# A change to a kernel

A Trainium2 kernel in raw Bass. Each change is traced through the code before it is run; then its result is given, and at the end why.

## The inputs

From the reference program:

~~~python
D_MODEL = 1024
BATCH = 1
SEQ = 1024
DEPTH = 2
GRID_W = 64
CTX_LEN = 256
MIX_WIDTH = D_MODEL
F_GROUPS = 4
F_CH = MIX_WIDTH // 2 // F_GROUPS
F_WIDTH = F_GROUPS * F_CH
H_DIFF = 4
DH = MIX_WIDTH // 2 // H_DIFF // 2
DV = 2 * DH
QK_WIDTH = H_DIFF * 2 * DH
ATT_WIDTH = H_DIFF * DV
F0 = 0
Q0 = F0 + F_WIDTH
K0 = Q0 + QK_WIDTH
V0 = K0 + QK_WIDTH
G0 = V0 + ATT_WIDTH
EVEN_IN = G0 + MIX_WIDTH
CONV_WIDTH = MIX_WIDTH
CONV_K = 3
ODD_IN = 4 * CONV_WIDTH
N_EVEN = (DEPTH + 1) // 2
N_ODD = DEPTH // 2
ROPE_BASE = 10000.0
Q_BLOCK = 128
EPS = 1e-6
ATTN_SCALE = DH ** -0.5
DEPTH_2 = 1
D_RG = D_MODEL
RG_BLOCK_W = 256
RG_BLOCKS = D_RG // RG_BLOCK_W
CONV_W = 4
RG_C = 8.0
HG_EXPAND = 128
HG_HEADS = D_MODEL // HG_EXPAND
HG_DK = HG_EXPAND
HG_DV = D_MODEL // HG_HEADS
HG_CHUNK = 32
F_MIN = 1e-30
D_FF = 4 * D_MODEL
NORM_EPS = 1e-6
SPLIT_SIZES = (D_RG, D_RG, HG_HEADS * HG_DK, HG_HEADS * HG_DK, HG_HEADS * HG_DV, HG_HEADS * HG_DV, D_MODEL, D_MODEL)
def setup_inputs(seed=0):
    out = dict(first_inputs(seed))
    for name, value in second_inputs(seed + 1).items():
        if name != "x":
            out[name + "_2"] = value
    return out
def setup_inputs(seed=0):
    import zlib
    import numpy as np
    out = dict(_drawn_inputs(seed))
    spreads = {}
    factors = {'even_q_norm': 8.0,
     'even_k_norm': 8.0,
     'even_lambda_q1': 8.0,
     'even_lambda_q2': 3.228,
     'even_subln': 6.681,
     'norm_mix_2': 7.257,
     'b_r_2': 45.131,
     'b_i_2': 35.306,
     'hg_norm_2': 24.88,
     'norm_mlp_2': 18.59,
     'norm_final_2': 7.419,
     'conv_b_2': 6.322}
    for name, (base, spread) in spreads.items():
        noise = np.random.default_rng([zlib.crc32(name.encode()), seed]).standard_normal(out[name].shape)
        drawn = base * np.exp(spread * noise) if base else spread * noise
        out[name] = __import__('jax').numpy.asarray(drawn.astype(out[name].dtype))
    for name, factor in factors.items():
        out[name] = (out[name] * factor).astype(out[name].dtype)
    return out
~~~

## The kernel

This version passes the check below. Parts that the changes do not touch are left out, as marked.

~~~python
import concourse.bass as bass
from concourse import mybir
import numpy as np
F32 = mybir.dt.float32
F32R = mybir.dt.float32r
I32 = mybir.dt.int32
ALU = mybir.AluOpType
ACT = mybir.ActivationFunctionType
AX = mybir.AxisListType
P = 128
D = 1024
N = 1024
NC = 256
NK = NC + N
KT = D // P
NT = N // P
GRID_W = 64
GROUPS = 4
HEADS = 4
DH = 64
# ... lines 21 to 24 left out
SCALE = DH ** -0.5
# ... lines 26 to 36 left out
    at, out = 0, {}
# ... lines 38 to 51 left out
def shape_tables():
    ident = np.eye(P, dtype=np.float32)
    ones = np.ones((P, P), np.float32)
    blocks = np.kron(np.eye(2), np.ones((64, 64))).astype(np.float32)
    basic = np.concatenate([ident, ones, blocks], axis=1)
# ... lines 57 to 65 left out
    half = DH // 2
    freqs = (np.float32(10000.0) ** (-np.arange(0, half, 2, dtype=np.float32) / np.float32(half))).astype(np.float32)
    d = np.arange(P) % DH
# ... lines 69 to 73 left out
    for lev in range(LEVELS):
        L = 1 << lev
        t = [x for x in range(P) if (x // L) % 2 == 1]
        for j, tt in enumerate(t):
# ... lines 78 to 83 left out
def build(nc, I, out_dram):
    names = {}
    def sem(name):
        if name not in names:
            names[name] = nc.alloc_semaphore(name)
        return names[name]
    base = 16512
    def at(name, offset, shape, dt=F32):
        return nc.alloc_sbuf_tensor_at(name, [P] + list(shape), dt, offset=base + offset)
    KB = 1024
# ... lines 94 to 100 left out
    ident, ones, blocks = basic[:, 0:P], basic[:, P:2 * P], basic[:, 2 * P:3 * P]
    identb = ident.rearrange("p (a t) -> p a t", a=1).to_broadcast([P, 8, P])
# ... lines 103 to 117 left out
    NLAM = Dv[:, 57:58]
# ... lines 119 to 121 left out
    x0 = y0 + 32 * KB
    t0 = x0 + 32 * KB
    Y = at("Y", y0, [KT, N])
    X = at("X", x0, [KT, N])
# ... lines 126 to 141 left out
    uf = at("uf", x0, [2, N])
    fa = at("fa", x0 + 8 * KB, [2, 2, 2, P])
    fb = at("fb", x0 + 12 * KB, [2, 2, 2, P])
    Zf = at("Zf", x0 + 16 * KB, [2, 4, 2, 2, P])
    tok = at("tok", x0 + 32 * KB, [2, 2, 4, 256])
    chan = at("chan", t0 + 34 * KB, [2 * P])
    qT = at("qT", x0, [HEADS, N])
    kT = at("kT", x0 + 16 * KB, [HEADS, NK])
    vT = at("vT", x0 + 36 * KB, [10, 4 * P])
    s0 = x0 + 56 * KB
    qsq = at("qsq", s0, [NK])
    qR = at("qR", s0 + 5 * KB, [NK])
    rope = at("rope", y0 + 16 * KB, [2, N])
    qz = at("qz", y0 + 24 * KB, [N])
# ... lines 156 to 172 stand in the diff
    sg = at("sg", t0 + 13 * KB, [N])
    cv2 = at("cv2", t0 + 17 * KB, [N])
    xp = at("xp", t0, [N + 3])
    xc = at("xc", t0 + 5 * KB, [2, N])
    xch = at("xch", t0 + 13 * KB, [2, N], F32R)
    mixg = at("mixg", t0 + 13 * KB, [2, N])
    xcl = at("xcl", t0 + 21 * KB, [2, N], F32R)
    gel = at("gel", t0 + 29 * KB, [2, N])
    ra = at("ra", t0 + 37 * KB, [2, N])
    ru = at("ru", t0 + 45 * KB, [N])
# ... lines 183 to 196 left out
    mk = [at(f"mk{lev}", off, [64], I32) for lev, off in enumerate(
# ... lines 198 to 203 left out
    PS = nc.alloc_psum_tensor("PS", [P, 4096], F32)
    def acc(s):
        return PS[:, s * 1024:(s + 1) * 1024]
    def bank(b, n=512, off=0):
        return PS[:, b * 512 + off:b * 512 + off + n]
# ... lines 209 to 237 left out
    def sp_program(sp):
        def unit_from(u, slot, dst, src):
            need = sp.snap(u + 1)
# ... lines 241 to 246 left out
        def units(phase, n_iter, cols, m):
            n = len(cols)
            with sp.Fori(1, n_iter + 1) as i:
                for j, (off, step) in enumerate(cols):
                    col = sp.snap(i * step + (off - step))
                    unit_from(i * n + (BASE[phase] + j - n), j % 2, Wraw[:, j % 2, :, :], m[:, :, bass.ds(col, P)])
# ... lines 253 to 255 left out
        for h in range(2):
            c = slice(h * 512, h * 512 + 512)
            for j in range(4):
                sp.dma_start(X[:, 2 * j:2 * j + 2, c], xk[:, 2 * j:2 * j + 2, c]).then_inc(sem(f"x_loaded{h}{j}"), 16)
# ... lines 260 to 283 left out
        with sp.Fori(0, 4) as i:
            for j, off in enumerate([0, 128, 1024, 1152, None, None, 6144, 6272]):
                u = i * 8 + (BASE["rg"] + j)
                if off is None:
                    blk = sp.snap(i * 1)
                    m = (w_r, w_i)[j - 4]
                    unit_from(u, j % 2, Wraw[:, j % 2, 0:4, :].rearrange("p (k m) c -> p k (m c)", k=2),
                              m[:, bass.ds(blk, 1), :, :].rearrange("p b k m -> p (b k) m"))
                else:
                    col = sp.snap(i * 256 + off)
                    unit_from(u, j % 2, Wraw[:, j % 2, :, :], w_in2[:, :, bass.ds(col, P)])
        with sp.Fori(0, 4) as i:
            for j in range(10):
                col = sp.snap(i * 256 + ((2048, 3072, 4096, 5120, 7168)[j % 5] + 128 * (j // 5)))
                unit_from(i * 10 + (BASE["hg"] + j), j % 2, Wraw[:, j % 2, :, :], w_in2[:, :, bass.ds(col, P)])
        units("ho", 4, [(0, 256), (128, 256)], squares["ho"])
        with sp.Fori(0, 4) as c:
            for j in range(8):
                col = sp.snap(c * 1024 + j * 128)
                unit_from(c * 16 + (BASE["mlp"] + j), j % 2, Wraw[:, j % 2, :, :], w_up[:, :, bass.ds(col, P)])
            for j in range(8):
                chunk = sp.snap(c * 1)
                unit_from(c * 16 + (BASE["mlp"] + 8 + j), j % 2, Wraw[:, j % 2, :, :],
                          w_down[:, bass.ds(chunk, 1), :, j * P:(j + 1) * P].rearrange("p c k m -> p (c k) m"))
        orow = out_dram.rearrange("b (t p) d -> p (b t) d", p=P)
        for t in range(NT):
            sp.wait_ge(sem("os_ready"), t + 1)
            sp.dma_start(orow[:, t, :], os_[:, t % 2, :]).then_inc(sem(f"stored{t % 2}"), 16)
        sp.wait_ge(sem("stored0"), 16 * (NT // 2))
        sp.wait_ge(sem("stored1"), 16 * (NT // 2))
    def pool_program(pool):
        def split(u, slot, tiles=KT):
            pool.wait_ge(hi_ready, u + 1)
            pool.tensor_tensor(Wlo[:, slot, 0:tiles, :], Wraw[:, slot, 0:tiles, :],
                               Whi[:, slot, 0:tiles, :].bitcast(F32), ALU.subtract).then_inc(lo_ready, 1)
        def splits(a, b):
            with pool.Fori(0, (b - a) // 2) as i:
                for s in range(2):
                    split(i * 2 + (a + s), (a + s) % 2)
# ... lines 323 to 344 stand in the diff
                split(i * 8 + (BASE["rg"] + j), j % 2, 4 if j in (4, 5) else KT)
        splits(BASE["hg"], UNITS)
    gate = lambda l: 24 * l + 16
    COPY, IDN, SQRT, SQUARE = ACT.Copy, ACT.Identity, ACT.Sqrt, ACT.Square
    def act_program(act):
        def split(u, slot, load, tiles=KT):
            act.wait_ge(w_loaded[slot], load)
            act.wait_ge(acc_ready, u + 1)
            act.activation(Whi[:, slot, 0:tiles, :], Wraw[:, slot, 0:tiles, :], COPY).then_inc(hi_ready, 1)
        def split_next(i, n, b, tiles=KT):
# ... lines 355 to 357 left out
        def norm(tag, src, n, tiles_hi, shift, b0, squares=True):
            for k in range(KT if squares else 0):
                act.wait_ge(sem("sq_free"), KT * NORM[tag] + k + 1)
                act.activation(sq[:, k % 2, 0:n], src[:, k, 0:n], SQUARE).then_inc(sem("sq_ready"), 1)
            act.wait_ge(sem("sq_free"), KT * (NORM[tag] + 1) + 2)
            act.activation(Rn[:, 0:n], bank(b0, n), SQRT, bias=EPSC, scale=1.0 / D).then_inc(sem("rms_root"), 1)
            if tiles_hi is None:
                return
            for k in range(KT):
                act.wait_ge(sem("scaled"), KT * NORM[tag] + k + 1)
                act.activation(tiles_hi[:, k, 0:n], tn[:, k % 2, 0:n], IDN, bias=shift(k)).then_inc(sem("norm_hi"), 1)
        def square(i, n, b, k, s, tag):
            evacuated(act, i, n, b)
            act.wait_ge(sem("sq_free"), k + (KT * NORM[tag] + 1))
            act.activation((sq2 if tag == "n4" else sq)[:, s, :], X[:, k, :], SQUARE).then_inc(sem("sq_ready"), 1)
        def split_y(tag):
            for k in range(KT):
                act.activation(Hh[:, k, :], Y[:, k, :], COPY).then_inc(sem("y_hi"), 1)
# ... lines 376 to 380 left out
        act.activation(small[:, 0:8], small[:, 0:8], ACT.Exp).then_inc(sem("lb_exp"), 1)
        act.wait_ge(sem("lam_abs"), 1)
        act.activation(small[:, 32:40], small[:, 24:32], ACT.Exp, scale=-1.0).then_inc(sem("lam_exp"), 1)
        act.wait_ge(sem("lamsum"), 1)
        act.activation(small[:, 8:10], bank(0, 2), ACT.Exp).then_inc(sem("lamexp"), 1)
        for h in range(2):
            for k in range(KT):
# ... lines 388 to 391 left out
                act.activation(xsq[:, n % 4, :], X[:, k, h * 512:h * 512 + 512], SQUARE).then_inc(sem("xsq_ready"), 1)
            act.wait_ge(sem("xsq_read"), KT * (h + 1))
            act.activation(Rx[:, h * 512:h * 512 + 512], bank(4 + h), SQRT, bias=EPSC, scale=1.0 / D).then_inc(sem("x_root"), 1)
# ... lines 395 to 397 left out
        for k in range(KT):
# ... lines 399 to 402 left out
            act.activation(tnx[:, k % 2, :], X[:, k, :], IDN, scale=A0[:, k:k + 1], bias=M[:, k, 0:1])
            act.drain()
            act.activation(Hh[:, k, :], tnx[:, k % 2, :], COPY).then_inc(sem("x_hi"), 1)
# ... lines 406 to 414 left out
        def context_root():
            act.wait_ge(sem("csq_read"), KT)
            act.activation(Rc[:, :], bank(6, NC), SQRT, bias=EPSC, scale=1.0 / D).then_inc(sem("c_root"), 1)
            act.dma_start(tok[:, :, :, :, :].rearrange("p h c a n -> p (h c a n)"), nW["token_dft"]).then_inc(sem("tok_loaded"), 16)
        def context_modulate():
            for k in range(KT):
# ... lines 421 to 423 left out
                act.activation(tnc[:, k % 2, :], Xc[:, k, :], IDN, scale=A0c[:, k:k + 1], bias=M[:, k, 1:2])
                act.drain()
                act.activation(Hch[:, k, :], tnc[:, k % 2, :], COPY).then_inc(sem("c_hi"), 1)
        def uf_out(g):
# ... lines 428 to 430 left out
            act.activation(uf[:, g % 2, :], acc(g % 2), COPY).then_inc(acc_free[g % 2], 1)
        def fold_copy(g):
            act.wait_ge(sem("chan_psum"), g + 1)
            act.activation(Zf[:, g % 2, 0:2, :, :, :].rearrange("p a h c n -> p (a h c n)"), bank(6, N), COPY).then_inc(sem("hi_copied"), 1)
        def fourier_out(g):
            act.wait_ge(sem("fourier_psum"), g + 1)
            act.activation(Y[:, g, :].rearrange("p (n a) -> p a n", a=4), bank(6, N).rearrange("p (a n) -> p a n", a=4),
                           COPY).then_inc(sem("fourier_out"), 1)
        def qk_square(c):
# ... lines 440 to 443 left out
            if c >= 4:
                act.activation(qsq[:, N:NK], bank(6, NC), SQUARE)
# ... lines 446 to 448 left out
            if c >= 4:
                act.activation(kraw[:, c % 2, N:NK], bank(6, NC), COPY).then_inc(sem("ctx_free"), 1)
            act.activation((qraw if c < 4 else kraw)[:, c % 2, 0:N], acc(u % 2), COPY).then_inc(acc_free[u % 2], 1)
        def qk_root(c):
            act.wait_ge(sem("qssq"), c + 1)
            act.wait_ge(sem("qR_free"), c + 1)
            act.activation(qR[:, 0:N], bank(4, N), SQRT, bias=EPSC, scale=1.0 / DH)
            if c >= 4:
                act.activation(qR[:, N:NK], bank(7, NC), SQRT, bias=EPSC, scale=1.0 / DH)
            act.drain().then_inc(sem("qroot"), 1)
        def v_copy(c):
# ... lines 460 to 464 left out
            act.activation(qsq[:, 0:N], acc(u % 2), COPY)
            act.activation(qsq[:, N:NK], bank(6, NC), COPY)
# ... lines 467 to 494 left out
        act.wait_ge(sem("qR_free"), 9)
        with act.Fori(0, 2) as i:
            for s in range(2):
                split_next(i, 2, BASE["g"] + s)
                got(act, i, 2, BASE["g"] + s)
                act.wait_ge(sem("sg_free"), i * 2 + (s + 1))
                act.activation((qsq, qR)[s][:, 0:N], acc(s), ACT.Silu).then_inc(acc_free[s], 1)
        with act.Fori(0, 2) as i:
            for s in range(2):
                split_next(i, 2, BASE["g"] + 4 + s)
# ... lines 505 to 530 stand in the diff
        act.dma_start(X[:, :, :].rearrange("p k n -> p (k n)"), nW["x"]).then_inc(sem("x_back"), 16)
        split_y("eo")
        with act.Fori(0, 4) as i:
            for s in range(2):
                split_next(i, 2, BASE["eo"] + s)
                square(i, 2, BASE["eo"] + s, i * 2 + s, s, "n1")
        norm("n1", X, N, Hh, lambda k: M[:, 24 + k, 0:1], 4, squares=False)
        with act.Fori(0, 8) as i:
            b = BASE["oi"]
            split_next(i, 4, b)
            got(act, i, 4, b)
            act.wait_ge(sem("cgs_free"), i + 1)
            act.activation(cgs[:, :], acc(0), COPY).then_inc(acc_free[0], 1)
# ... lines 544 to 551 left out
        with act.Fori(0, 4) as i:
# ... lines 553 to 555 left out
        norm("n2", X, N, Hh, lambda k: ZERO[:, 0:1], 4, squares=False)
        with act.Fori(0, 4) as i:
            b = BASE["rg"]
            for m in range(2):
# ... lines 560 to 562 left out
                act.activation(xp[:, 3:3 + N], acc(m), COPY).then_inc(acc_free[m], 1)
                act.wait_ge(sem("xc_ready"), i * 2 + (m + 1))
                act.activation(xch[:, m, :], xc[:, m, :], COPY).then_inc(sem("xch_ready"), 1)
# ... lines 566 to 572 left out
            act.activation(ra[:, 1, :], bank(4, N), ACT.Sigmoid, bias=P2[:, bass.ds(i * 2 + (COL2["b_r_2"] + 1), 1)]).then_inc(sem("rg_psum_read"), 1)
            act.activation(ra[:, 0, :], acc(0), ACT.Sigmoid, bias=P2[:, bass.ds(i * 2 + COL2["b_r_2"], 1)]).then_inc(acc_free[0], 1)
            split_next(i, 8, b + 5)
            got(act, i, 8, b + 5)
            act.activation(Y[:, i * 2 + 1, :], bank(6, N), ACT.Sigmoid, bias=P2[:, bass.ds(i * 2 + (COL2["b_i_2"] + 1), 1)]).then_inc(sem("rg_psum_read"), 1)
            act.activation(Y[:, i * 2, :], acc(1), ACT.Sigmoid, bias=P2[:, bass.ds(i * 2 + COL2["b_i_2"], 1)]).then_inc(acc_free[1], 1)
            split_next(i, 8, b + 6)
            for m in range(2):
                act.drain()
                act.wait_ge(sem("ru_free"), i * 2 + (m + 1))
                act.activation(ru[:, :], ra[:, m, :], ACT.Tanh, scale=NSPL[:, bass.ds(i * 2 + m, 1)])
                act.drain()
                act.activation(ra[:, m, :], ra[:, m, :], ACT.Exp, scale=SPL[:, bass.ds(i * 2 + m, 1)]).then_inc(sem("a_ready"), 1)
# ... lines 586 to 595 left out
        def head_norm(h):
# ... lines 597 to 600 left out
            act.activation(hroot, hss, SQRT, bias=EPSC, scale=1.0 / P).then_inc(sem("horoot"), 1)
# ... lines 602 to 608 left out
        def f_out(h):
            u = BASE["hg"] + 5 * h + 1
            split_next(0, 2, u)
            if h:
                act.wait_ge(sem("kt_psum"), h)
                act.activation(hkt[:, :], bank(6, N), COPY).then_inc(sem("kt_ready"), 1)
# ... lines 615 to 618 left out
            act.activation(hk[:, :], acc(u % 2), ACT.Sigmoid, scale=-1.0).then_inc(acc_free[u % 2], 1)
        for h in range(HG_HEADS):
# ... lines 621 to 630 left out
            act.activation(hkt[:, :], acc(u % 2), COPY).then_inc(acc_free[u % 2], 1)
            split_next(0, 2, u + 1)
            act.wait_ge(sem("vt_psum"), h + 1)
            act.activation(hvt[:, :], bank(6, N), COPY).then_inc(sem("vt_ready"), 1)
# ... lines 635 to 647 left out
        act.activation(hkt[:, :], bank(6, N), COPY).then_inc(sem("kt_ready"), 1)
# ... lines 649 to 651 left out
        with act.Fori(0, 4) as i:
# ... lines 653 to 655 left out
        norm("n3", X, N, Hh, lambda k: ZERO[:, 0:1], 4, squares=False)
        def mlp_chunk(c, last):
            for k in range(8):
# ... lines 659 to 663 left out
                act.activation(Uh[:, k, :], sq2[:, k % 2, :], COPY).then_inc(sem("uh_ready"), 1)
# ... lines 665 to 673 left out
        for t in range(NT):
# ... lines 675 to 677 left out
            act.activation(os_[:, t % 2, :], acc(t % 2), COPY).then_inc(sem("os_ready"), 1)
    def dve_program(dve):
        stt, tt, ts = dve.scalar_tensor_tensor, dve.tensor_tensor, dve.tensor_scalar
        def norm(tag, src, n, hi, lo, gain, shift):
# ... lines 682 to 684 left out
            for k in range(KT + 1):
                if k < KT:
                    dst = tn[:, k % 2, 0:n] if hi is not None else src[:, k, 0:n]
                    dve.drain()
                    stt(dst, src[:, k, 0:n], gain(k), Rn[:, 0:n], ALU.mult, ALU.mult).then_inc(sem("scaled"), 1)
# ... lines 690 to 699 left out
        def residual(tag, layer):
            with dve.Fori(0, 4) as i:
                for s in range(2):
                    got(dve, i, 2, BASE[tag] + s)
                    k = i * 2 + s
                    if layer is None:
                        tt(X[:, k, :], X[:, k, :], acc(s), ALU.add).then_inc(acc_free[s], 1)
                    else:
                        stt(X[:, k, :], acc(s), M[:, i * 2 + (gate(layer) + s), 0:1], X[:, k, :], ALU.mult,
                            ALU.add).then_inc(acc_free[s], 1)
# ... lines 710 to 732 left out
        def scale_tile(h, k):
            c = slice(h * 512, h * 512 + 512)
            tt(X[:, k, c], X[:, k, c], Rx[:, c], ALU.mult).then_inc(sem("x_scaled"), 1)
        def bias_of(a, n):
            return P1[:, COL1["ada_b"] + a:COL1["ada_b"] + a + n].rearrange("p (a b) -> p a b", b=1).to_broadcast([P, n, 2])
        def modulation(j):
# ... lines 739 to 743 left out
            tt(M[:, 2 * j:2 * j + 2, :], ps[:, 0:2, :], bias_of(2 * j, 2), ALU.add)
            tt(M[:, 8 + 2 * j:10 + 2 * j, :], ps[:, 2:4, :], bias_of(8 + 2 * j, 2), ALU.add)
            dve.drain()
            g = P1[:, COL1["norm_g"] + 2 * j:COL1["norm_g"] + 2 * j + 2]
            stt(A0c[:, 2 * j:2 * j + 2], M[:, 8 + 2 * j:10 + 2 * j, 1], 1.0, g, ALU.add, ALU.mult)
            stt(A0[:, 2 * j:2 * j + 2], M[:, 8 + 2 * j:10 + 2 * j, 0], 1.0, g, ALU.add, ALU.mult)
# ... lines 750 to 767 left out
        ts(w, z, 2.0, None, ALU.add)
        dve.drain()
        dve.reciprocal(w, w)
# ... lines 771 to 775 left out
        ts(pz, s2, 1.0 / 17, None, ALU.mult)
        for q in (15, 13, 11, 9, 7, 5, 3):
            dve.drain()
            stt(pz, pz, 1.0 / q, s2, ALU.add, ALU.mult)
        dve.drain()
        stt(pz, pz, 1.0, w, ALU.add, ALU.mult)
        dve.drain()
        ts(w, lam, -1.0, 0.0, ALU.mult, ALU.max)
        dve.drain()
        stt(pz, pz, 2.0, w, ALU.mult, ALU.add)
        dve.drain()
        ts(SPL, pz, -RG_C, None, ALU.mult)
        ts(NSPL, pz, RG_C, None, ALU.mult)
        sm = small[:, 0:8]
        dve.wait_ge(sem("lb_exp"), 1)
        dve.reciprocal(small[:, 24:32], sm)
# ... lines 792 to 796 left out
        ts(LB, LB, 0.0, 1.0, ALU.max, ALU.min)
        dve.drain()
        ts(OMLB, LB, -1.0, 1.0, ALU.mult, ALU.add)
        ts(SUBG, P1[:, COL1["even_subln"]:COL1["even_subln"] + 1], 1.0 - LAM_INIT, None, ALU.mult)
        dve.wait_ge(sem("lamexp"), 1)
        tt(NLAM, small[:, 9:10], small[:, 8:9], ALU.subtract)
        dve.drain()
        ts(NLAM, NLAM, -LAM_INIT, None, ALU.add)
        dve.drain()
        dve.wait_ge(sem("c_root"), 1)
        dve.reciprocal(Rc[:, :], Rc[:, :])
# ... lines 808 to 810 left out
        for g in range(GROUPS):
# ... lines 812 to 815 left out
            tt(fa[:, :, :, :, :], lo, Z[:, 0:2, :, :, :], ALU.add)
            tt(fb[:, :, :, :, :], lo, Z[:, 0:2, :, :, :], ALU.subtract)
            dve.drain().then_inc(sem("fold_done"), 1)
            tt(Z[:, 0, :, :, :], fa[:, 0, :, :, :], fa[:, 1, :, :, :], ALU.add)
            tt(Z[:, 2, :, :, :], fa[:, 0, :, :, :], fa[:, 1, :, :, :], ALU.subtract)
            tt(Z[:, 1, :, 0, :], fb[:, 0, :, 0, :], fb[:, 1, :, 1, :], ALU.subtract)
            tt(Z[:, 1, :, 1, :], fb[:, 0, :, 1, :], fb[:, 1, :, 0, :], ALU.add)
            tt(Z[:, 3, :, 0, :], fb[:, 0, :, 0, :], fb[:, 1, :, 1, :], ALU.add)
# ... lines 824 to 831 left out
        for c in range(8):
            ph, n, dst, off = ("q", N, qT, 0) if c < 4 else ("k", NK, kT, NC)
# ... lines 834 to 837 left out
            dve.reciprocal(qR[:, 0:n], qR[:, 0:n])
            dve.drain()
            stt(qz[:, :], (qraw if ph == "q" else kraw)[:, s, 0:N], g, qR[:, 0:N], ALU.mult, ALU.mult)
            if ph == "k":
                stt(kT[:, hd, 0:NC], kraw[:, s, N:NK], g, qR[:, N:NK], ALU.mult, ALU.mult)
# ... lines 843 to 848 left out
            tt(dst[:, hd, off:off + N], qz[:, :], qzs[:, :], ALU.add)
            dve.drain()
        with dve.Fori(0, 2) as i:
            for s in range(2):
                h = dve.snap(i * 256 + s * 128)
                dve.wait_ge(sem("v_psum"), i * 2 + (s + 1))
                dve.tensor_copy(vT[:, 2:10, bass.ds(h, P)], bank(4, N).rearrange("p (t v) -> p t v", v=P))
                dve.tensor_copy(vT[:, 0:2, bass.ds(h, P)], bank(7, 2 * P).rearrange("p (t v) -> p t v", v=P))
# ... lines 857 to 860 left out
        def gate_column(t):
            dve.wait_ge(sem("gate_turned"), t + 1)
            tt(M[:, 16 + 2 * t:18 + 2 * t, :], bank(6 + t % 2, 4).rearrange("p (a b) -> p a b", b=2), bias_of(16 + 2 * t, 2), ALU.add).then_inc(sem("gate_done"), 1)
        for u in range(8):
            if u:
                gate_column(2 * u - 2)
                gate_row(2 * u - 1)
                gate_column(2 * u - 1)
            gate_row(2 * u)
            if u < 4:
                evacuated(dve, 0, 2, BASE["g"] + u)
                tt(Y[:, u, :], Y[:, u, :], (qsq, qR)[u % 2][:, 0:N], ALU.mult).then_inc(sem("sg_free"), 1)
        gate_column(14)
        gate_row(15)
        gate_column(15)
# ... lines 876 to 914 stand in the diff
        dve.drain()
        for b in range(8):
            dve.wait_ge(sem("osc_free"), b + 1)
            tt(osc[:, b % 2, :, :], obig[:, 4 * b:4 * b + 4, :],
               ocol[:, 64 + 4 * b:68 + 4 * b].rearrange("p (a b) -> p a b", b=1).to_broadcast([P, 4, P]), ALU.mult).then_inc(sem("osc_ready"), 1)
            dve.wait_ge(sem("oT_psum"), b + 1)
            yv = Y[:, 4 + b // 2, (b % 2) * 512:(b % 2) * 512 + 512]
            stt(yv, bank(6 + b % 2), SUBG, yv, ALU.mult, ALU.mult).then_inc(sem("oT_free"), 1)
        rendezvous("dve", dve)
        split_y("eo")
        dve.wait_ge(sem("x_back"), 16)
        residual("eo", 0)
        norm("n1", X, N, Hh, Hl, lambda k: A1[:, k:k + 1], lambda k: M[:, 24 + k, 0:1])
# ... lines 928 to 931 left out
        with dve.Fori(0, 8) as i:
            b = BASE["oi"]
            w = [P1[:, bass.ds(i + (cw + 8 * t), 1)] for t in range(3)]
# ... lines 935 to 938 left out
            ts(cv[:, :], up[:, 0:N], w[0], None, ALU.mult)
            dve.drain()
            stt(cv2[:, :], up[:, 1:1 + N], w[1], cv[:, :], ALU.mult, ALU.add)
            dve.drain()
            stt(cv[:, :], up[:, 2:2 + N], w[2], cv2[:, :], ALU.mult, ALU.add)
# ... lines 944 to 952 left out
        norm("n2", X, N, Hh, Hl, lambda k: P1[:, COL1["norm_mix_2"] + k:COL1["norm_mix_2"] + k + 1], lambda k: ZERO[:, 0:1])
        dve.memset(xp[:, :], 0.0)
        dve.drain().then_inc(sem("xp_free"), 1)
        with dve.Fori(0, 4) as i:
            b = BASE["rg"]
            for m in range(2):
                w = [P2[:, bass.ds(i * 2 + (COL2["conv_w_2"] + 8 * t + m), 1)] for t in range(4)]
                cb = P2[:, bass.ds(i * 2 + (COL2["conv_b_2"] + m), 1)]
                evacuated(dve, i, 8, b + m)
                ts(xc[:, m, :], xp[:, 3:3 + N], w[3], cb, ALU.mult, ALU.add)
                for t in (2, 1, 0):
                    dve.drain()
                    ins = stt(xc[:, m, :], xp[:, t:t + N], w[t], xc[:, m, :], ALU.mult, ALU.add)
                ins.then_inc(sem("xc_ready"), 1)
# ... lines 967 to 970 left out
            for m in range(2):
# ... lines 972 to 979 left out
                stt(tmp, tmp, 1.0, ru[:, :], ALU.add, ALU.mult).then_inc(sem("w_ready"), 1)
# ... lines 981 to 983 left out
                dve.tensor_tensor_scan(tmp, ra[:, m, :], yf, 0.0, ALU.mult, ALU.add)
# ... lines 985 to 992 left out
        def scores_in(h, lev):
            L = 1 << lev
# ... lines 995 to 1007 left out
        def decay_on(lev):
            L = 1 << lev
# ... lines 1010 to 1015 left out
        def states(h):
            dve.wait_ge(sem("kv_psum"), h + 1)
            for c in range(1, 8):
# ... lines 1019 to 1021 left out
                else:
                    stt(hS[:, c - 1, :], hS[:, c - 2, :], hdec[:, c - 1:c], kv, ALU.mult, ALU.add)
                dve.drain()
            dve.drain().then_inc(sem("states_ready"), 1)
        def row_sums(h):
            dve.wait_ge(sem("hosq"), h + 1)
            dve.tensor_reduce(hss, hg[:, :].rearrange("p (c v) -> p c v", v=P), AX.X, ALU.add).then_inc(sem("hossq"), 1)
        def row_scale(h):
            dve.wait_ge(sem("horoot"), h + 1)
            dve.reciprocal(hroot, hroot)
# ... lines 1032 to 1034 left out
        def mix_in(h):
            dve.drain()
            dve.wait_ge(sem("hoT_psum"), h + 1)
            stt(hm[:, :], bank(6, N), P1[:, COL1["hg_norm_2"]:COL1["hg_norm_2"] + 1], hm[:, :], ALU.mult, ALU.mult)
            dve.drain()
            tt(Y[:, h, :], Y[:, h, :], hm[:, :], ALU.add)
            dve.drain().then_inc(sem("y_done"), 1)
        dve.wait_ge(sem("mk_loaded"), 16 * LEVELS)
        for h in range(HG_HEADS):
# ... lines 1044 to 1049 left out
            ts(hF[:, :], hF[:, :], omlb, lb, ALU.mult, ALU.add)
            ts(hk[:, :], hk[:, :], omlb, None, ALU.mult).then_inc(sem("hk_ready"), 1)
            dve.drain()
            ts(hF[:, :], hF[:, :], F_MIN, None, ALU.max)
# ... lines 1054 to 1087 left out
        norm("n3", X, N, Hh, Hl, lambda k: P2[:, COL2["norm_mlp_2"] + k:COL2["norm_mlp_2"] + k + 1], lambda k: ZERO[:, 0:1])
        dve.drain()
        with dve.Fori(0, 4) as c:
# ... lines 1091 to 1098 left out
            for k in range(8):
                got(dve, c, 16, BASE["mlp"] + 8 + k)
                tt(X[:, k, :], X[:, k, :], acc(k % 2), ALU.add).then_inc(acc_free[k % 2], 1)
            dve.drain()
        dve.drain()
        norm("n4", X, N, None, None, lambda k: P2[:, COL2["norm_final_2"] + k:COL2["norm_final_2"] + k + 1], None)
    def pe_program(pe):
        mm = pe.matmul
        def products(i, n, b, rhs, start=0, kt=KT, first=False):
# ... lines 1108 to 1111 left out
            for h in range(2):
                c = slice(h * 512, h * 512 + 512)
                out = acc(slot)[:, c]
                for k in range(kt):
                    if first and h == 0:
                        first(k)
                    mm(out, Whi[:, slot, k, :], hi[:, k, c], start=(k == 0), stop=False)
                    mm(out, Whi[:, slot, k, :], lo[:, k, c], start=False, stop=False)
                    last = mm(out, Wlo[:, slot, k, :], hi[:, k, c], start=False, stop=(k == kt - 1))
            last.then_inc(acc_ready, 1)
        def unit(i, n, b, rhs=(Hh, Hl), first=False):
            products(i, n, b, rhs, first=first)
        def norm_sum(tag, n, b0, k, s, start=False, stop=False):
            ring = sq2 if tag == "n4" else sq
            pe.wait_ge(sem("sq_ready"), k + (KT * NORM[tag] + 1))
            for c in range(0, n, 512):
                w = min(512, n - c)
                ins = mm(PS[:, b0 * 512 + c:b0 * 512 + c + w], ones, ring[:, s, c:c + w], start=start, stop=stop)
            ins.then_inc(sem("sq_free"), 1)
        def norm_sums(tag, n, b0):
            for k in range(KT):
                norm_sum(tag, n, b0, k, k % 2, k == 0, k == KT - 1)
        def h_tile(tag):
            return lambda k: pe.wait_ge(sem("norm_lo"), KT * NORM[tag] + k + 1)
        for name, n in (("osc_free", 2), ("sq_free", 2)):
            pe.sem_inc(sem(name), n)
        pe.sem_inc(acc_ready, 2)
        pe.sem_inc(acc_free[0], 1)
        pe.sem_inc(acc_free[1], 1)
        pe.wait_ge(sem("const_loaded"), 32)
        pe.wait_ge(sem("mrow_cleared"), 1)
        for t in range(2):
            mm(bank(6 + t, 256), ident, mrow[:, t, :], start=True, stop=True)
        pe.wait_ge(sem("lamprod"), 1)
        mm(bank(0, 2), ones[0:64, :], small[0:64, 16:18], start=True, stop=True).then_inc(sem("lamsum"), 1)
        for h in range(2):
            for k in range(KT):
                n = KT * h + k
                pe.wait_ge(sem("xsq_ready"), n + 1)
                mm(bank(4 + h), ones, xsq[:, n % 4, :], start=(k == 0), stop=(k == KT - 1)).then_inc(sem("xsq_read"), 1)
        def column_tiles(out, W, sem_done):
            for k in range(KT):
                r = 32 * (k % 4)
                ins = mm(out[r:r + 2], cs[:, k, :], W[:, k, :], start=(k < 4), stop=(k >= 4))
            ins.then_inc(sem(sem_done), 1)
        def modulation(j):
# ... lines 1158 to 1168 left out
            for t in range(2):
                for a in range(2):
                    ins = mm(bank(4 + j % 2, 2, 4 * t + 2 * a), mrow[:, t, a * P:(a + 1) * P], pick[:, :], start=True, stop=True)
            ins.then_inc(sem("m_psum"), 1)
        def first_products(k):
            pe.wait_ge(sem("x_lo"), k + 1)
            for u in range(2):
# ... lines 1176 to 1178 left out
                for h in range(2):
                    c = slice(h * 512, h * 512 + 512)
                    mm(acc(u)[:, c], Whi[:, u, k, :], Hh[:, k, c], start=(k == 0), stop=False)
                    mm(acc(u)[:, c], Whi[:, u, k, :], Hl[:, k, c], start=False, stop=False)
                    last = mm(acc(u)[:, c], Wlo[:, u, k, :], Hh[:, k, c], start=False, stop=(k == KT - 1))
# ... lines 1184 to 1196 left out
        for k in range(KT):
# ... lines 1198 to 1200 left out
            mm(bank(6, NC), ones, xsq[:, k % 4, 0:NC], start=(k == 0), stop=(k == KT - 1)).then_inc(sem("csq_read"), 1)
        pe.wait_ge(sem("chan_loaded"), 16)
        def half(u, h):
# ... lines 1204 to 1207 left out
            c = slice(h * 512, h * 512 + 512)
            out = acc(slot)[:, c]
            for k in range(KT):
                mm(out, Whi[:, slot, k, :], Hh[:, k, c], start=(k == 0), stop=False)
                mm(out, Whi[:, slot, k, :], Hl[:, k, c], start=False, stop=False)
                last = mm(out, Wlo[:, slot, k, :], Hh[:, k, c], start=False, stop=(k == KT - 1))
            return last
        def chan_dft(g):
# ... lines 1216 to 1224 left out
            for t in range(NT):
                ins = mm(bank(4 + t // 2, 256, (t % 2) * 256), uf[:, g % 2, t * P:(t + 1) * P], chan[:, :], start=True, stop=True)
            ins.then_inc(sem("chan_psum"), 1)
        def token_dft(g):
# ... lines 1229 to 1232 left out
            for a in range(4):
                for q in range(4):
                    ins = mm(bank(6, 256, a * 256), Zf[:, g % 2, a, q // 2, q % 2, :], tok[:, q // 2, q % 2, a, :], start=(q == 0), stop=(q == 3))
            ins.then_inc(sem("fourier_psum"), 1)
        def qk_sum(c):
# ... lines 1238 to 1240 left out
            for h in range(2):
                ins = mm(bank(4 + h), blocks, qsq[:, h * 512:(h + 1) * 512], start=True, stop=True)
            if c >= 4:
                ins = mm(bank(7, NC), blocks, qsq[:, N:NK], start=True, stop=True)
            ins.then_inc(sem("qssq"), 1)
        def context(u):
            s = u % 2
            for k in range(KT):
                mm(bank(6, NC), Whi[:, s, k, :], Hch[:, k, :], start=(k == 0), stop=False)
                mm(bank(6, NC), Whi[:, s, k, :], Hcl[:, k, :], start=False, stop=False)
                last = mm(bank(6, NC), Wlo[:, s, k, :], Hch[:, k, :], start=False, stop=(k == KT - 1))
            return last
        def v_turn(c):
# ... lines 1254 to 1256 left out
            for t in range(10):
                out = bank(4 + t // 4, P, (t % 4) * P) if t < 8 else bank(7, P, (t - 8) * P)
                ins = pe.transpose(out, qsq[:, t * P:(t + 1) * P], ident)
            ins.then_inc(sem("v_psum"), 1)
# ... lines 1261 to 1311 left out
        def gate_turn(t):
# ... lines 1313 to 1315 left out
            for a in range(2):
                ins = mm(bank(6 + t % 2, 2, 2 * a), vrow[:, a * P:(a + 1) * P], pick[:, :], start=True, stop=True)
            ins.then_inc(sem("gate_turned"), 1)
        pe.wait_ge(sem("v_out"), 5)
        pe.wait_ge(sem("vrow_cleared"), 1)
        for t in range(2):
            mm(bank(4 + t, 256), ident, vrow[:, :], start=True, stop=True)
        gate_tiles(0)
        for u in range(1, 8):
            half(BASE["g"] + u, 0)
            gate_turn(2 * u - 2)
            gate_tiles(2 * u - 1)
            half(BASE["g"] + u, 1).then_inc(acc_ready, 1)
            gate_turn(2 * u - 1)
            gate_tiles(2 * u)
        gate_turn(14)
# ... lines 1332 to 1369 stand in the diff
            for t in range(4):
                ins = pe.transpose(bank(6 + b % 2, P, t * P), osc[:, b % 2, t, :], ident)
            ins.then_inc(sem("oT_psum"), 1)
            pe.drain().then_inc(sem("osc_free"), 1)
        rendezvous("pe", pe)
        def dense(ph, tag, norm_tag):
            unit(0, 2, BASE[ph], first=lambda k: pe.wait_ge(sem("y_lo"), KT * SPLIT[ph] + k + 1))
            unit(0, 2, BASE[ph] + 1)
            norm_sum(norm_tag, N, 4, 0, 0, start=True)
            with pe.Fori(1, 4) as i:
# ... lines 1380 to 1385 left out
        with pe.Fori(0, 8) as i:
            for j in range(4):
                unit(i, 4, BASE["oi"] + j, first=h_tile("n1") if j == 0 else False)
        rendezvous("pe", pe)
        dense("oo", "oo", "n2")
        with pe.Fori(0, 4) as i:
            b = BASE["rg"]
            for j in range(8):
                if j not in (4, 5):
                    unit(i, 8, b + j, first=h_tile("n2") if j == 0 else False)
# ... lines 1396 to 1401 left out
                for m in (1, 0):
                    for h in range(2):
                        c = slice(h * 512, h * 512 + 512)
                        out = (acc(slot) if m == 0 else bank(4 + 2 * slot, N))[:, c]
                        for k in range(2):
                            w = 2 * k + m
                            mm(out, Whi[:, slot, w, :], xch[:, k, c], start=(k == 0), stop=False)
                            mm(out, Whi[:, slot, w, :], xcl[:, k, c], start=False, stop=False)
                            last = mm(out, Wlo[:, slot, w, :], xch[:, k, c], start=False, stop=(k == 1))
# ... lines 1411 to 1414 left out
        def diagonal(h):
# ... lines 1416 to 1418 left out
            for c in range(8):
                t = slice(c * P, (c + 1) * P)
                ins = mm(bank(4, P, c * P), hk[:, t], hq[:, h % 2, t], start=True, stop=True)
            ins.then_inc(sem("diag_psum"), 1)
        def level(h, lev):
            L = 1 << lev
# ... lines 1425 to 1429 left out
            for c, z in enumerate(chunks(hZ[:, lev % 2, :])):
                right = z.rearrange("p (b two l) -> p b two l", two=2, l=L)[:, :, 1, :]
                ins = mm(bank(4 + lev % 2, 64, c * 64).rearrange("p (b l) -> p b l", l=L), z, right, start=True, stop=True)
            ins.then_inc(sem("level_psum"), 1)
        def turned(tile, name):
            for c, x in enumerate(chunks(tile)):
                ins = pe.transpose(bank(6, P, c * P), x, ident)
            ins.then_inc(sem(name), 1)
# ... lines 1438 to 1449 left out
        def increments(h):
            pe.wait_ge(sem("kt_ready"), h + 1)
            for c in range(7):
                t = slice(c * P, (c + 1) * P)
                ins = mm(bank(6, P, c * P), hkt[:, t], hvt[:, t], start=True, stop=True)
            ins.then_inc(sem("kv_psum"), 1)
        def output_rows(h):
            pe.wait_ge(sem("states_ready"), h + 1)
            pe.wait_ge(sem("level_read"), LEVELS * (h + 1))
            for c in range(8):
                t = slice(c * P, (c + 1) * P)
                ins = mm(bank(6, P, c * P), hP[:, t], hvt[:, t], start=True, stop=(c == 0))
                if c:
                    ins = mm(bank(6, P, c * P), hq[:, h % 2, t], hS[:, c - 1, :], start=False, stop=True)
            ins.then_inc(sem("ho_psum"), 1)
# ... lines 1465 to 1509 left out
        def mlp_chunk(c, last):
            for j in range(8):
                unit(c, 16, BASE["mlp"] + j, first=h_tile("n3") if j == 0 else False)
            for j in range(8):
                unit(c, 16, BASE["mlp"] + 8 + j, (Uh, Ul),
                     first=(lambda k: pe.wait_ge(sem("ul_ready"), c * 8 + (k + 1))) if j == 0 else False)
# ... lines 1516 to 1522 left out
        for t in range(NT):
            if t >= 2:
                pe.wait_ge(sem("os_ready"), t - 1)
            for k in range(KT):
                ins = pe.transpose(acc(t % 2)[:, k * P:(k + 1) * P], X[:, k, t * P:(t + 1) * P], ident)
            ins.then_inc(sem("out_psum"), 1)
# ... lines 1529 to 1570 left out
~~~

## The check

Each version is built for the chip and then run in the instruction-level simulator with its race detector on. The run must end, and the outputs must be finite and agree with the reference within bounds. A version can fail by a data race, a semaphore race, a deadlock, NaN or inf, wrong values, a read of memory that it has not written, or a refusal by the build. The simulator fills memory that was never written with NaN and refuses most reads of bytes that still belong to an earlier tile. The race detector takes semaphore waits and drains, with what follows from them, as order. Queue order serves between TensorE's matmuls and transposes, except in the row-tile case below; on another engine it does not order a compute instruction's write after an earlier compute instruction's read, whatever the distance. It also counts as data races, when nothing orders them, two engines on one PSUM bank and 32-partition quadrant, reads included; two matmuls from different row tiles of one tiling mode into one bank and quadrant; and two Pool instructions in which different Q7 cores both read or both write the same 16 partitions, the cores being counted from each operand's start partition. A wait on an engine's compute instruction covers its earlier compute instructions. Most reads of SBUF or PSUM bytes last written under another tensor's name are refused, padding included.

## Change 1, to the kernel above

~~~diff
--- before.py
+++ after.py
@@ -156,17 +156,14 @@
     qraw = at("qraw", x0 + 48 * KB, [2, N])
     kraw = at("kraw", x0 + 46 * KB, [2, NK])
     qzs = at("qzs", y0 + 28 * KB, [N])
-    prob = [[at(f"prob{s}{m}", off, [NK]) for m, off in enumerate(pair)]
-            for s, pair in enumerate(((16 * KB, 21 * KB), (48 * KB, 53 * KB), (26 * KB, 58 * KB)))]
-    obig = at("obig", x0 + 56 * KB, [32, 2 * DH])
-    probT = at("probT", x0 + 72 * KB, [2, 10, P])
-    qs = at("qs", 31 * KB, [2, P])
-    osq = at("osq", 63 * KB, [2, 2 * DH])
-    acol = at("acol", x0 + 82 * KB, [3, 16])
-    ocol = at("ocol", x0 + 82 * KB + 256, [96])
-    osc = at("osc", 16 * KB, [2, 4, P])
-    S0, S1, PT, OUT = 0, NK, 2 * NK, 3 * NK
-    BLOCKS = HEADS * NT
+    prob = at("prob", 0, [2, 2, NK])
+    probT = at("probT", 20 * KB, [2, 10, P])
+    qs = at("qs", 30 * KB, [2, 2, P])
+    acol = at("acol", 32 * KB, [2, 16])
+    ocol = at("ocol", 33 * KB, [96])
+    obig = at("obig", 34 * KB, [32, 2 * DH])
+    osq = at("osq", 50 * KB, [32 // 4, 2 * DH])
+    osc = at("osc", 54 * KB, [2, 4, P])
     cgs = at("cgs", t0, [N])
     up = at("up", t0 + 4 * KB, [N + 2])
     cv = at("cv", t0 + 9 * KB, [N])
@@ -323,22 +320,16 @@
         pool.sem_inc(lo_ready, 2)
         splits(0, BASE["eo"])
         pool.wait_ge(phase_end, 3)
-        def block_query(b):
-            if b >= 2:
-                pool.wait_ge(sem("s0_psum"), 3 * (b - 1))
-                pool.wait_ge(sem("s1_psum"), 3 * (b - 1))
-            pool.tensor_scalar(qs[:, b % 2, :], qT[:, b // NT, (b % NT) * P:(b % NT + 1) * P], SCALE, None,
-                               ALU.mult).then_inc(sem("qs_ready"), 1)
-        def block_square(b):
-            pool.wait_ge(sem("o_ready"), b + 1)
-            if b >= 2:
-                pool.wait_ge(sem("o_summed"), b - 1)
-            pool.tensor_tensor(osq[:, b % 2, :], obig[:, b, :], obig[:, b, :], ALU.mult).then_inc(sem("osq_ready"), 1)
-        for b in range(BLOCKS + 5):
-            if b < BLOCKS:
-                block_query(b)
-            if b >= 5:
-                block_square(b - 5)
+        pool.memset(qs[:, :, :, :], 0.0)
+        pool.drain()
+        with pool.Fori(0, 16) as j:
+            for s in range(2):
+                h, c = pool.snap(j // 4), pool.snap((j % 4) * 256 + s * 128)
+                pool.wait_ge(sem("s_psum"), j * 4 + (2 * s + 2))
+                for m in range(2):
+                    r = slice(64 * m, 64 * m + 64)
+                    pool.tensor_copy(qs[r, s, m, :].rearrange("p (a n) -> p a n", a=1), qT[r, bass.ds(h, 1), bass.ds(c, P)]).then_inc(sem("qs_ready"), 1)
+                    pool.drain()
         splits(BASE["eo"], BASE["rg"])
         with pool.Fori(0, 4) as i:
             for j in range(8):
@@ -505,26 +496,36 @@
                 got(act, i, 2, BASE["g"] + 4 + s)
                 act.activation(Y[:, i * 2 + (4 + s), :], acc(s), ACT.Silu).then_inc(acc_free[s], 1)
         rendezvous("act", act)
-        def exps(b):
-            for m in range(2):
-                act.wait_ge(sem("negmax"), 2 * b + m + 1)
-                act.activation(prob[b % 3][m][:, :], PS[:, (S0, S1)[m]:(S0, S1)[m] + NK], ACT.Exp,
-                               bias=acol[:, b % 3, 5 + m:6 + m], accum_out=acol[:, b % 3, 7 + m:8 + m]).then_inc(sem("exp_ready"), 1)
-        def weights_out(b):
-            act.wait_ge(sem("pt_psum"), b + 1)
-            if b:
-                act.wait_ge(sem("o_psum"), b)
-            act.activation(probT[:, b % 2, :, :].rearrange("p t n -> p (t n)"), PS[:, PT:PT + NK], COPY).then_inc(sem("pt_ready"), 1)
-        def output_out(b):
-            act.wait_ge(sem("o_psum"), b + 1)
-            act.activation(obig[:, b, :], PS[:, OUT:OUT + P], IDN, scale=acol[:, b % 3, 9:10]).then_inc(sem("o_ready"), 1)
-        for c in range(BLOCKS + 4):
-            if c >= 4:
-                output_out(c - 4)
-            if 3 <= c < BLOCKS + 3:
-                weights_out(c - 3)
-            if c < BLOCKS:
-                exps(c)
+        def exps(i, s, m):
+            if m == 0:
+                act.wait_ge(sem("o_psum"), i + (s + 1))
+            act.wait_ge(sem("negmax"), i * 2 + (2 * s + m + 1))
+            act.activation(prob[:, s, m, :], PS[:, 1536 * m:1536 * m + NK], ACT.Exp, bias=acol[:, s, 2 + m:3 + m],
+                           scale=SCALE, accum_out=acol[:, s, 4 + m:5 + m]).then_inc(sem("exp_ready"), 1)
+        def weights_out(i, s, g):
+            n = 4 if g < 2 else 2
+            act.wait_ge(sem("pt_psum"), i * 3 + (3 * s + g + 1))
+            act.activation(probT[:, s, 4 * g:4 * g + n, :], bank(6 + g % 2, n * P).rearrange("p (t n) -> p t n", n=P),
+                           COPY).then_inc(sem("pt_ready"), 1)
+        def output_out(i, s):
+            act.wait_ge(sem("o_psum"), i + (s + 3))
+            act.activation(obig[:, i + s, :], bank(7, P), IDN, scale=acol[:, s, 6:7]).then_inc(sem("o_ready"), 1)
+        def tile_pair(i, s, back):
+            weights_out(back, 1 - s, 0)
+            weights_out(back, 1 - s, 1)
+            exps(i, s, 0)
+            weights_out(back, 1 - s, 2)
+            exps(i, s, 1)
+            output_out(back, 1 - s)
+        exps(0, 0, 0)
+        exps(0, 0, 1)
+        with act.Fori(0, 15) as j:
+            tile_pair(j * 2, 1, j * 2)
+            tile_pair(j * 2 + 2, 0, j * 2)
+        tile_pair(30, 1, 30)
+        for g in range(3):
+            weights_out(30, 1, g)
+        output_out(30, 1)
         act.wait_ge(sem("ossq"), 1)
         act.activation(ocol[:, 32:64], ocol[:, 0:32], SQRT, bias=EPSC, scale=1.0 / (2 * DH)).then_inc(sem("oroot"), 1)
         rendezvous("act", act)
@@ -876,39 +877,34 @@
         dve.drain()
         stt(A1, M[:, 32:40, 0], 1.0, P1[:, COL1["norm_g"] + 8:COL1["norm_g"] + 16], ALU.add, ALU.mult)
         rendezvous("dve", dve)
-        def shifts(b):
-            s = b % 3
-            for i in range(2):
-                dve.wait_ge(sem("s0_psum"), 3 * b + i + 1)
-                dve.reduce_max(acol[:, s, i:i + 1], bank(i), AX.X)
-            dve.wait_ge(sem("s0_psum"), 3 * b + 3)
-            dve.wait_ge(sem("s1_psum"), 3 * b + 3)
-            dve.reduce_max(acol[:, s, 2:4], bank(2).rearrange("p (m n) -> p m n", m=2), AX.X)
-            dve.drain()
-            dve.tensor_reduce(acol[:, s, 5:6], acol[:, s, 0:3], AX.X, ALU.max, negate=True).then_inc(sem("negmax"), 1)
-            dve.reduce_max(acol[:, s, 4:5], bank(3, N), AX.X)
-            dve.drain()
-            dve.tensor_reduce(acol[:, s, 6:7], acol[:, s, 3:5], AX.X, ALU.max, negate=True).then_inc(sem("negmax"), 1)
-        def combine(b):
-            s = b % 3
-            dve.wait_ge(sem("exp_ready"), 2 * b + 2)
-            if b >= 3:
-                dve.wait_ge(sem("o_ready"), b - 2)
-            dve.reciprocal(acol[:, s, 9:11], acol[:, s, 7:9])
-            dve.drain()
-            stt(acol[:, s, 11:12], acol[:, s, 7:8], acol[:, s, 10:11], NLAM, ALU.mult, ALU.mult)
-            dve.drain()
-            stt(prob[s][0][:, :], prob[s][1][:, :], acol[:, s, 11:12], prob[s][0][:, :], ALU.mult, ALU.add).then_inc(sem("weights_ready"), 1)
-        def block_sum(b):
-            dve.wait_ge(sem("osq_ready"), b + 1)
-            dve.tensor_reduce(ocol[:, b:b + 1], osq[:, b % 2, :], AX.X, ALU.add).then_inc(sem("o_summed"), 1)
-        for c in range(BLOCKS + 6):
-            if c < BLOCKS:
-                shifts(c)
-            if 1 <= c < BLOCKS + 1:
-                combine(c - 1)
-            if c >= 6:
-                block_sum(c - 6)
+        def front(i, s):
+            for m in range(2):
+                dve.wait_ge(sem("s_psum"), i * 2 + (2 * s + m + 5))
+                dve.reduce_max(acol[:, s, m:m + 1], PS[:, 1536 * m:1536 * m + NK], AX.X)
+                dve.drain()
+                ts(acol[:, s, 2 + m:3 + m], acol[:, s, m:m + 1], -SCALE, None, ALU.mult).then_inc(sem("negmax"), 1)
+        def combine(i, s):
+            dve.wait_ge(sem("exp_ready"), i * 2 + (2 * s + 2))
+            dve.reciprocal(acol[:, s, 6:8], acol[:, s, 4:6])
+            dve.drain()
+            stt(acol[:, s, 8:9], acol[:, s, 4:5], acol[:, s, 7:8], NLAM, ALU.mult, ALU.mult)
+            dve.drain()
+            stt(prob[:, s, 0, :], prob[:, s, 1, :], acol[:, s, 8:9], prob[:, s, 0, :], ALU.mult, ALU.add).then_inc(sem("weights_ready"), 1)
+        front(0, 0)
+        combine(0, 0)
+        with dve.Fori(0, 15) as j:
+            for s in (1, 0):
+                front(j * 2 + (0 if s else 2), s)
+                combine(j * 2 + (0 if s else 2), s)
+        front(30, 1)
+        combine(30, 1)
+        dve.wait_ge(sem("o_ready"), 32)
+        for q in range(4):
+            o8 = obig[:, 8 * q:8 * q + 8, :]
+            tt(osq[:, :, :], o8, o8, ALU.mult)
+            dve.drain()
+            dve.tensor_reduce(ocol[:, 8 * q:8 * q + 8], osq[:, :, :], AX.X, ALU.add)
+            dve.drain()
         dve.drain().then_inc(sem("ossq"), 1)
         dve.wait_ge(sem("oroot"), 1)
         dve.reciprocal(ocol[:, 64:96], ocol[:, 32:64])
@@ -1332,38 +1328,48 @@
         gate_tiles(15)
         gate_turn(15)
         rendezvous("pe", pe)
-        def scores(b):
-            s, h = b % 2, b // NT
-            pe.wait_ge(sem("qs_ready"), b + 1)
-            if b:
-                pe.wait_ge(sem("exp_ready"), 2 * b)
-            for i, (k1, w1, k0, w0) in enumerate(((0, 256, 0, 512), (256, 512, 512, 512), (768, 512, 1024, 256))):
-                mm(PS[:, S1 + k1:S1 + k1 + w1], qs[64:128, s, :], kT[64:128, h, k1:k1 + w1], start=True, stop=True).then_inc(sem("s1_psum"), 1)
-                if i == 2:
-                    pe.wait_ge(sem("s1_psum"), 3 * b + 1)
-                mm(PS[:, S0 + k0:S0 + k0 + w0], qs[0:64, s, :], kT[0:64, h, k0:k0 + w0], start=True, stop=True).then_inc(sem("s0_psum"), 1)
-        def turn(b):
-            pe.wait_ge(sem("weights_ready"), b + 1)
-            if b:
-                pe.wait_ge(sem("pt_ready"), b)
-            if b >= 2:
-                pe.wait_ge(sem("o_ready"), b - 1)
+        def scores(i, s, m, first=False):
+            h = pe.snap(i // 8)
+            pe.wait_ge(sem("qs_ready"), i * 2 + (2 * s + 2))
+            if not first:
+                pe.wait_ge(sem("exp_ready"), i * 2 + (2 * s + m - 1))
+            for c in range(0, NK, 512):
+                w = min(512, NK - c)
+                ins = mm(PS[:, 1536 * m + c:1536 * m + c + w].rearrange("p (a n) -> p a n", a=1), qs[:, s, m, :],
+                         kT[:, bass.ds(h, 1), c:c + w], start=True, stop=True)
+            ins.then_inc(sem("s_psum"), 1)
+        def turn(i, s, g, first=False):
+            if g == 0:
+                pe.wait_ge(sem("weights_ready"), i + (s + 1))
+            if g == 1 and not first:
+                pe.wait_ge(sem("o_ready"), i + s)
+            elif g == 2 or (g == 0 and not first):
+                pe.wait_ge(sem("pt_ready"), i * 3 + (3 * s + g // 2))
+            for t in range(4 * g, min(4 * g + 4, 10)):
+                ins = pe.transpose(bank(6 + g % 2, P, (t % 4) * P), prob[:, s, 0, t * P:(t + 1) * P], ident)
+            ins.then_inc(sem("pt_psum"), 1)
+        def output(i, s):
+            hc = pe.snap((i // 8) * P)
+            pe.wait_ge(sem("pt_ready"), i * 3 + (3 * s + 3))
             for t in range(10):
-                ins = pe.transpose(PS[:, PT + t * P:PT + (t + 1) * P], prob[b % 3][0][:, t * P:(t + 1) * P], ident)
-            ins.then_inc(sem("pt_psum"), 1)
-        def output(b):
-            h = b // NT
-            pe.wait_ge(sem("pt_ready"), b + 1)
-            for t in range(10):
-                ins = mm(PS[:, OUT:OUT + P], probT[:, b % 2, t, :], vT[:, t, h * P:(h + 1) * P], start=(t == 0), stop=(t == 9))
+                ins = mm(bank(7, P), probT[:, s, t, :], vT[:, t, bass.ds(hc, P)], start=(t == 0), stop=(t == 9))
             ins.then_inc(sem("o_psum"), 1)
-        for c in range(BLOCKS + 3):
-            if c < BLOCKS:
-                scores(c)
-            if 2 <= c < BLOCKS + 2:
-                turn(c - 2)
-            if c >= 3:
-                output(c - 3)
+        def tile_pair(i, s, back, first=False):
+            scores(i, s, 0)
+            turn(back, 1 - s, 0, first)
+            turn(back, 1 - s, 1, first)
+            scores(i, s, 1)
+            turn(back, 1 - s, 2, first)
+            output(back, 1 - s)
+        scores(0, 0, 0, True)
+        scores(0, 0, 1, True)
+        tile_pair(0, 1, 0, True)
+        with pe.Fori(1, 16) as j:
+            tile_pair(j * 2, 0, j * 2 - 2)
+            tile_pair(j * 2, 1, j * 2)
+        for g in range(3):
+            turn(30, 1, g)
+        output(30, 1)
         for b in range(8):
             pe.wait_ge(sem("osc_ready"), b + 1)
             pe.wait_ge(sem("oT_free"), b + 1)
~~~

### Trace

1. The hunks, in order.
   - Buffers: `prob` becomes one tensor at 0, `probT` at 20 KB, `qs` grows to [2, 2, P] at 30 KB, `acol` at 32 KB, `ocol` at 33 KB, `obig` at 34 KB, `osq` at 50 KB, `osc` at 54 KB. `S0`, `S1`, `PT`, `OUT` and `BLOCKS` go.
   - Pool: `block_query` and `block_square` go. In their place come a memset of `qs` and a loop of 16 x 2 x 2 copies from `qT`, waiting on `s_psum` and incrementing `qs_ready`.
   - ACT: `exps`, `weights_out` and `output_out` become loop forms on `negmax`, `o_psum`, `pt_psum`, `pt_ready`, `exp_ready` and `o_ready`, with PSUM banks 0-2, 3-5, 6 and 7.
   - DVE: `shifts`, `combine` and `block_sum` become `front`, `combine` and four closing square-and-sum passes. Waits are on `s_psum`, `exp_ready` and `o_ready`.
   - PE: `scores`, `turn` and `output` are re-cut in loops. `s0_psum` and `s1_psum` become the single `s_psum`.

2. Layout. `prob` is 2*2*1280*4 = 20480 bytes, ending at 20 KB. `probT` is 2*10*128*4 = 10240, ending at 30 KB. `qs` is 2048, ending at 32 KB. `acol` takes 128 bytes and `ocol` 384, each inside its own KB. `obig` is 32*128*4 = 16384, from 34 to 50 KB. `osq` is 4096, ending at 54 KB, and `osc` 4096, ending at 58 KB. The new tensors do not overlap each other. What else is placed in 0-58 KB is in left-out lines, so nothing is claimed there beyond the rendezvous before the phase.

3. PSUM. Map m = 0 covers columns 0-1279 (banks 0-2) and m = 1 covers 1536-2815 (banks 3-5). Each `scores` matmul is 512, 512 or 256 columns inside one bank, as the Trainium skill's PSUM page requires. Transposes use banks 6, 7, 6, and the output uses bank 7. The query tile is zero in the other map's 64 partitions, because of `pool.memset(qs[:, :, :, :], 0.0)`, so the 128-row contraction gives one map only. The arithmetic holds.

4. Pool's first trip, j = 0, s = 0. The line is `pool.wait_ge(sem("s_psum"), j * 4 + (2 * s + 2))`, so the wait is for `s_psum` >= 2. Only after it do the two copies each run `.then_inc(sem("qs_ready"), 1)`. At j = 0, s = 1 the wait is 4; at j = 15, s = 1 it is 64. These numbers fit a count that starts at 4: two free slots of two maps each.

5. PE's first trip. `scores(0, 0, 0, True)` runs `pe.wait_ge(sem("qs_ready"), i * 2 + (2 * s + 2))`, which is `qs_ready` >= 2. `first=True` removes only the `exp_ready` wait. Its increment, `ins.then_inc(sem("s_psum"), 1)`, follows the matmuls and so follows that wait. Question: does anything else raise `s_psum` to 2 beforehand?

6. The starting credits. The printed list in `pe_program` is `for name, n in (("osc_free", 2), ("sq_free", 2)):` with `pe.sem_inc(sem(name), n)`, followed by `acc_ready`, `acc_free[0]` and `acc_free[1]`. `s_psum` is not there, and no hunk touches that list. The kernel before the change names `s0_psum` and `s1_psum`, not `s_psum`, in every printed line, and every left-out line is unchanged by the diff. The only printed increment of `s_psum` is the one in `scores`. So it starts at 0, Pool waits for 2 and PE waits for Pool.

7. Could a left-out line give the credit? It would have to increment a name that nothing in the printed passing version waits on. The other consumers test the expectation. DVE's first `front(0, 0)` waits for `i * 2 + (2 * s + m + 5)`, which is 5 for the first `scores` result. With 0 credits the first `scores` would make it 1. The numbers therefore ask for a credit of exactly 4 that the printed list lacks.

8. `o_psum` gives a second, independent check. ACT's first `exps(0, 0, 0)` waits for `o_psum` >= 0 + 0 + 1 = 1. The first `output` on PE comes in `tile_pair(0, 1, 0, True)`, after `turn`, which needs `weights_ready`. DVE signals `weights_ready` in `combine` after `exp_ready` >= 2, and `exp_ready` comes from ACT's `exps`. So the chain `exps` -> `exp_ready` -> `combine` -> `turn` -> `output` -> `o_psum` -> `exps` also closes on itself unless `o_psum` starts above 0.

9. Here the passing version settles the starting value. Before the change `output_out(b)` waits for `sem("o_psum")` >= b + 1 and each `output(b)` adds one. Had a credit of 2 existed, `output_out(0)` could have read the bank before its matmuls, an unordered read on PSUM. The count before therefore starts at 0. The new `output_out(0, 0)` waits for 3 and wants a credit of 2. No hunk adds it, so ACT stops at its first `exps` even if step 6 were wrong about `s_psum`.

10. The other new counts are plain. `turn` skips its `o_ready` wait and its group-0 `pt_ready` wait on the first tile with `first`. For tile 0, group 2 waits for `pt_ready` >= 0*3 + 0 + 1 = 1, and `output(0, 0)` waits for 3. `weights_out` at tile 0 waits for `pt_psum` 1, 2, 3. `exp_ready` in `scores(0, 1, 0)` is 2 - 1 = 1, and in `scores(0, 1, 1)` it is 2. These start from 0 and need no credit.

11. Operands. `pool.tensor_copy` reads and writes SBUF only, at partitions 0-63 or 64-127 on both sides. `reduce_max` and ACT's `Exp` each read one PSUM tensor. The GpSimd ban on PSUM from the Trainium skill's PSUM page is kept. The runtime offsets `pool.snap(j // 4)` and `pe.snap((i // 8) * P)` depend on the builder's handling of division, and that handling is not printed.

12. Does anything race before the stop? After the rendezvous Pool runs the memset, drains and stops at `s_psum`. PE stops at `qs_ready`, DVE at `s_psum` >= 5 and ACT at `o_psum` >= 1. The memset's bytes at 30-32 KB follow `pool.wait_ge(phase_end, 3)`. No later access of the attention phase begins, so no attention race is reached.

13. Weighing. The certain fault on every schedule is a wait cycle: Pool on `s_psum` >= 2, PE on `qs_ready` >= 2, with ACT on `o_psum` >= 1 beside it. Neither semaphore gets the starting credits its counts assume. A build refusal over register division, or a clash of the new addresses with left-out ones, is possible but rests on no printed line. The forecast is a hang at the start of attention.

Verdict before the run: it deadlocks (chance of passing: 3 in 100).

### Result

The version deadlocked.

~~~text
DeadlockException: Deadlock detected!
simulate(): machine quiescent with 30 timeline(s) still parked — deadlock:
  Core 0: PE waits for PL, PL waits for PE.
  The program has branches, so an instruction said to be still to come may never run.
  Core 0: PE is stuck at I-6683 (Matmult, kernel.py:1338): qs_ready (Sem133) is 0 and must be >= 2. PL I-761 (TensorCopy, kernel.py:331) would add 1, but comes 2 instructions after I-13356, where PL is stuck; 3 more instructions would add to it.
  Core 0: PL is stuck at I-13356 (FusedRegOps, just before kernel.py:331): s_psum (Sem132) is 0 and must be >= 2. PE I-6685 (Matmult, kernel.py:1338) would add 1, but comes 2 instructions after I-6683, where PE is stuck; 7 more instructions 
~~~

## Trying a fix

Steps 4 to 7 found this: PE at `qs_ready` >= 2, PL at `s_psum` 0, needing 2. Steps 8 and 9 found the `o_psum` twin, not shown before the message is cut. A repair can supply 4 and 2 credits in PE's starting list, ahead of PE's own increments.

~~~diff
--- before.py
+++ after.py
@@ -1130,5 +1130,5 @@
         def h_tile(tag):
             return lambda k: pe.wait_ge(sem("norm_lo"), KT * NORM[tag] + k + 1)
-        for name, n in (("osc_free", 2), ("sq_free", 2)):
+        for name, n in (("osc_free", 2), ("sq_free", 2), ("s_psum", 4), ("o_psum", 2)):
             pe.sem_inc(sem(name), n)
         pe.sem_inc(acc_ready, 2)
~~~

With the credits, Pool fills both `qs` slots, `front(0, 0)` waits for 5 and gets it from the first `scores`, and `exps` of tile t waits for the output of tile t - 2. The other counts close by hand through tile 31. The remaining risk is the layout: something in a left-out line may use 0 to 16 KB or 32 to 48 KB, which the earlier buffers avoided. A pass is likely. Chance of passing: 83 in 100.

The patched version passed the check.

The run confirms that 4 credits for `s_psum` and 2 for `o_psum` let the whole attention phase end with correct values and no race report; it was not run on a chip. The patch cures the fault: each slot's reuse wait keeps its order, and no overlap or part of the change is given up. The two credits were not tested apart. The forecast's layout doubt about left-out lines was a guess, and the check reported no clash.

## Why change 1 failed

A wait for at least a count passes only if the starting credits plus the increments that can come before it reach that count. The rule is from the code and the message.

The kernel before the change needed no credits on its score and output semaphores: `block_query` skipped its waits under `if b >= 2`, and `exps` had no `o_psum` wait. A chip would hang too (not run): the Trainium skill's page on debugging hangs lists unsatisfiable semaphore waits as a cause.

The trace in hindsight. The forecast was right, by the right cause. Steps 4 to 6 decided it and hold. Recounted: 64 for Pool's last wait, 5 for `front(0, 0)`, 3 for `output_out(0, 0)`.

Step 6 leaned on left-out lines adding no `s_psum`; the message's value of 0 settles that. The message, as far as it is printed, does not name ACT's `o_psum` wait of steps 8 and 9. The patched version gives `o_psum` 2 and passes, but no run tested that credit alone, so those steps rest on the printed counts. The layout doubt of step 2 and the register division of step 11 are settled by the patched version, as far as the build and the simulator go.

To carry over. When a rewrite replaces guarded first waits (`if b >= 2`) by uniform loop counts, or adds a wait of that kind as `exps` does on `o_psum`, compute each new semaphore's first wait on every engine and check that the starting increments include exactly the credit those counts assume.
